# A change to a kernel

A Trainium2 kernel in Tile. Each change is traced through the code before it is run; then its result is given, and at the end why.

## The inputs

From the reference program:

~~~python
D_MODEL = 2048
BATCH = 1
SEQ = 128
DEPTH = 2
DEC_BATCH = 1
DEC_SEQ = 128
PAST_LEN = 128
GRID_W = 64
HEAD_DIM = 128
MLA_HEADS = D_MODEL // (2 * HEAD_DIM)
MLA_Q_LORA = 3 * D_MODEL // 8
MLA_KV_LORA = D_MODEL // 4
MLA_NOPE_DIM = 128
MLA_ROPE_DIM = 64
MLA_V_DIM = 128
GQA_HEADS = D_MODEL // (2 * HEAD_DIM)
GQA_KV_HEADS = 2
DIFF_HEADS = D_MODEL // (2 * HEAD_DIM)
D_FF = ((8 * D_MODEL // 3 + 255) // 256) * 256
CONV_W = 3
ROPE_BASE = 10000.0
EPS = 1e-6
Q_BLOCK = 128
N_EVEN = (DEPTH + 1) // 2
N_ODD = DEPTH // 2
N_IN_AB = MLA_Q_LORA + MLA_KV_LORA + MLA_ROPE_DIM + (GQA_HEADS + 2 * GQA_KV_HEADS) * HEAD_DIM
N_IN_C = DIFF_HEADS * (2 * HEAD_DIM + 2 * HEAD_DIM + 2 * HEAD_DIM)
MLA_SCALE = (MLA_NOPE_DIM + MLA_ROPE_DIM) ** -0.5
HEAD_SCALE = HEAD_DIM ** -0.5
kernel_name = "hybrid_mla_gqa_diffattn_convffn_prefix_dit_step"
~~~

The reference program's inputs, by name, type and shape:

~~~text
x_prompt: float32 [1, 128, 2048]
x_sample: float32 [1, 128, 2048]
cache_mla_ckv: float32 [1, 1, 128, 512]
cache_mla_krope: float32 [1, 1, 128, 64]
cache_gqa_k: float32 [1, 1, 128, 2, 128]
cache_gqa_v: float32 [1, 1, 128, 2, 128]
cache_diff_k: float32 [1, 1, 128, 8, 2, 128]
cache_diff_v: float32 [1, 1, 128, 8, 256]
c: float32 [1, 2048]
c_ctx: float32 [2048]
w_ada: float32 [2, 2048, 12288]
b_ada: float32 [2, 12288]
g_norm_mix: float32 [2, 2048]
g_norm_ffn: float32 [2, 2048]
w_in_ab: float32 [1, 2048, 2880]
g_mla_q: float32 [1, 768]
w_mla_q_up: float32 [1, 768, 1536]
g_mla_kv: float32 [1, 512]
w_mla_kv_up: float32 [1, 512, 2048]
g_gqa_q: float32 [1, 128]
g_gqa_k: float32 [1, 128]
w_out_ab: float32 [1, 2048, 2048]
w_in_c: float32 [1, 2048, 6144]
lambda_q1: float32 [1, 128]
lambda_k1: float32 [1, 128]
lambda_q2: float32 [1, 128]
lambda_k2: float32 [1, 128]
g_diff_sub: float32 [1, 256]
w_out_c: float32 [1, 2048, 2048]
w_ffn_up: float32 [2, 2048, 11264]
w_ffn_conv: float32 [2, 3, 11264]
b_ffn_conv: float32 [2, 11264]
w_ffn_down: float32 [2, 5632, 2048]
g_final: float32 [2048]
~~~

## The kernel

This version passes the check below. Parts that the changes do not touch are left out, as marked.

~~~python
import math
from contextlib import ExitStack
import numpy as np
import concourse.bass as bass
import concourse.tile as tile
from concourse import mybir
from concourse._compat import with_exitstack
F32 = mybir.dt.float32
F32R = mybir.dt.float32r
AF = mybir.ActivationFunctionType
ALU = mybir.AluOpType
AX = mybir.AxisListType
PSUM = bass.MemoryType.PSUM
P = 128
D = 2048
KD = D // P
T = 128
NT = 2 * T
ROW = 2 * NT
SHIFT = 448
NL = 2
GRID_W = 64
EPS = 1e-6
MLA_SCALE = (128 + 64) ** -0.5
HEAD_SCALE = 128 ** -0.5
D_FF = 5632
NFF = D_FF // P
NQ = 2
KQ = NFF // NQ
TB = 16
LAMBDA_INIT = 0.8 - 0.6 * math.exp(-0.3 * 1)
_FIELDS = [
    ("ident", 128), ("ones", 128), ("pick", 32), ("inv", 5), ("mhalf", 16),
    ("rch", 128), ("rsh", 128), ("rcm", 128), ("rsm", 128),
    ("cond", 32), ("bada", NL * 6 * KD),
# ... lines 36 to 39 left out
_AT = {}
# ... lines 41 to 44 left out
NCONST = _n
RATE = {"in0": 0.35, "in": 0.5, "in3": 0.25, "heads": 1.05, "out0": 1.2, "c": 0.65, "outc": 0.65}
FRATE = {"up": 0.7, "down": 1.42}
PEW = {"heads": 1.0, "out0": 1.0, "c": 0.5}
QUIET = [4, 3, 3]
LATE = 3
EARLY = (2, 5, 8, 11, 13)
SENT = (4, 8, 12, 14, 16)
FINE = 4
LAG = 2
AS_MADE = [(c, i - LAG * c) for i in range(KD + 2 * LAG) for c in (2, 1, 0) if 0 <= i - LAG * c < KD]
IN_TURN = ([(c, k) for k in range(12) for c in range(3)] + [(c, k) for c in range(3) for k in range(12, KD)])
LAST_LATE = ([(c, k) for c in range(3) for k in range(8)] + [(c, k) for c in range(3) for k in range(8, 14)]
             + [(c, k) for c in range(3) for k in range(14, KD)])
ROWS = [(0, j, q) for q in range(4) for j in (1, 0)]
ROWS += [(0, j, q) for j in (2, 4, 3) for q in range(4)]
ROWS += [(0, 5, 0)]
ROWS += [(1, 2, 1), (1, 2, 2), (1, 2, 3)]
ROWS += [(1, j, q) for j in (4, 3) for q in range(4)]
ROWS += [(1, 5, 0)]
FEATS = [(0, 5, 1), (0, 5, 2), (0, 5, 3)]
FEATS += [(1, j, q) for j in (1, 0) for q in range(4)]
FEATS += [(1, 2, 0)]
FEATS += [(1, 5, 1), (1, 5, 2), (1, 5, 3)]
RLIMIT = {"ab": 20, "ffn0": 21, "c": 32, "ffn1": 33}
FLIMIT = {"ab": 0, "ffn0": 12, "c": 12, "ffn1": 15}
SUMMED = [22, 24, 26, 28, 31]
INV = {2048: 0, 768: 1, 512: 2, 128: 3, 256: 4}
@with_exitstack
def step_kernel(ctx: ExitStack, tc: tile.TileContext, A: dict):
    nc = tc.nc
    pe, dve, act, pool, sp = nc.tensor, nc.vector, nc.scalar, nc.gpsimd, nc.sync
    keep = ctx.enter_context(tc.tile_pool(name="keep", bufs=1))
    wpool = ctx.enter_context(tc.tile_pool(name="wpool", bufs=3))
    tmp = ctx.enter_context(tc.tile_pool(name="tmp", bufs=2))
    small = ctx.enter_context(tc.tile_pool(name="small", bufs=4))
    pacc = ctx.enter_context(tc.tile_pool(name="pacc", bufs=3, space=PSUM))
    pmisc = ctx.enter_context(tc.tile_pool(name="pmisc", bufs=1, space=PSUM))
    ppool = {}
    def banks(name):
        return tc.tile_pool(name=name, bufs=1, space=PSUM)
    uid = [0]
    def nm(s):
        uid[0] += 1
        return f"{s}_{uid[0]}"
    def T_(pl, shape, tag, dt=F32, bufs=None):
        kw = {} if bufs is None else {"bufs": bufs}
        return pl.tile(shape, dt, tag=tag, name=nm(tag), **kw)
    T_(wpool, [P, 48], "pad", bufs=1)
    cst = T_(keep, [P, NCONST], "cst")
    sp.dma_start(out=cst, in_=A["cst"])
    def C(name):
        a, w = _AT[name]
        return cst[:, a:a + w]
    ident, ones = C("ident"), C("ones")
    def inv(n):
        a = _AT["inv"][0] + INV[n]
        return cst[:, a:a + 1]
    x = T_(keep, [P, KD, NT], "x")
    mod = T_(keep, [P, NL, 6, KD, 2], "mod")
    scl = T_(keep, [P, NL, 2, KD, 2], "scl")
    condw = T_(keep, [P, KD, 32], "condw")
    pool.memset(condw, 0.0)
    act.activation(condw[:, :, 0:2], C("cond").rearrange("p (k r) -> p k r", r=2), AF.Silu)
    def load_cw(l):
        ada["cw"] = T_(keep, [P, 4, 2 * NFF], "convw")
        tc.keep_in_program_order(sp.dma_start(out=ada["cw"], in_=A["wconv"][:, l]))
    chains = []
    def step():
        for g in list(chains):
            if next(g, chains) is chains:
                chains.remove(g)
    def start(g):
        if next(g, chains) is not chains:
            chains.append(g)
    def flush():
        while chains:
            step()
    def stat_init():
        return {"acc": None, "n": 0, "last": None}
    def stat_add(st, src, n, eng=pool):
        st["n"] += 1
        if st["n"] == 1:
            st["acc"] = T_(keep, [P, NT], "sqacc")
            act.activation(st["acc"], src, AF.Square)
            return
        sq = T_(tmp, [P, NT], "sq", bufs=2)
        act.activation(sq, src, AF.Square)
        if st["n"] == n:
            st["last"] = sq
        else:
            eng.tensor_tensor(out=st["acc"], in0=st["acc"], in1=sq, op=ALU.add)
    def rstd(cols, n):
        v = T_(small, [P, 2], "rv")
        at = 0
        for ps in cols:
            w = n // len(cols)
            dve.tensor_scalar(out=v[:, at:at + w], in0=ps, scalar1=EPS, scalar2=None, op0=ALU.add)
            at += w
        r = T_(small, [P, 2], "rr")
        pool.tensor_tensor(out=r[:, :n], in0=v[:, :n], in1=C("mhalf")[:, :n], op=ALU.pow)
        return r
    def bank():
        return T_(pmisc, [P, 512], "misc")
    def att_bank():
        return T_(ppool["att"], [P, 512], "att", bufs=3)
    def stat_rstd(st, width, bank=bank):
        ps = bank()
        for g in range(2):
            t = slice(g * T, (g + 1) * T)
            pe.matmul(ps[:, g:g + 1], st["acc"][:, t], inv(width), start=True, stop=False)
            pe.matmul(ps[:, g:g + 1], st["last"][:, t], inv(width), start=False, stop=True)
        return rstd([ps[:, 0:2]], 2)
    def diagonal(r, cols):
        dg = T_(tmp, [P, 2 * T], "diag", bufs=1)
        for i, c in enumerate(cols):
            dve.tensor_scalar(out=dg[:, i * T:(i + 1) * T], in0=ident, scalar1=r[:, c:c + 1],
                              scalar2=None, op0=ALU.mult)
        return dg
    def spread(dg, cols=(0, 1), bank=bank):
        ps = bank()
        n = len(cols) * T
        pe.matmul(ps[:, :n], ones, dg[:, :n], start=True, stop=True)
        return ps[:, :n]
    def split(out_hi, out_lo, src, pin=lambda i: i):
        pin(act.copy(out_hi, src))
        pin(dve.tensor_tensor(out=out_lo, in0=src, in1=out_hi.bitcast(F32), op=ALU.subtract))
    fine = [False]
    class Weights:
        def __init__(self, src, nblk, per_tile, cycle=0):
            self.src, self.nblk, self.per = src, nblk, per_tile
            self.cycle = cycle
            self.at, self.blocks = 0, []
            self.half = None
        def load(self):
            raw = T_(wpool, [P, 4, 512], "raw").rearrange("p g n -> p (g n)")
            sp.dma_start(out=raw, in_=self.src[self.at])
            self.at += 1
            return raw
        def ahead(self, pin):
            if not self.half:
                self.half = [self.load(), 0]
            raw, lo = self.half
            self.blocks += self.halves(raw, lo, pin)
            self.half = None if lo else [raw, 8]
        def halves(self, raw, lo, pin=lambda i: i):
            wh = T_(wpool, [P, 1024], "wh", F32R, bufs=4)
            wl = T_(wpool, [P, 1024], "wl", F32R, bufs=4)
            for at in range(0, 8, FINE):
                s = slice(at * P, (at + FINE) * P)
                split(wh[:, s], wl[:, s], raw[:, (lo + at) * P:(lo + at + FINE) * P], pin)
            return [(wh[:, b * P:(b + 1) * P], wl[:, b * P:(b + 1) * P]) for b in range(8)]
        def chunk(self):
            while len(self.blocks) < self.nblk:
                if self.half:
                    self.ahead(lambda i: i)
                    continue
                n = self.per
                if self.cycle:
                    n = min(n, self.cycle - self.at * n % (-(-self.cycle // n) * n))
                n *= self.nblk if self.per < TB else 1
                raw = T_(wpool, [P, 4, 512], "raw").rearrange("p g n -> p (g n)")
                sp.dma_start(out=raw[:, :n * P], in_=self.src[self.at, :, :n * P])
                self.at += 1
                n0 = FINE if fine[0] else 8
                for lo in range(0, n, n0):
                    hi = min(lo + n0, n)
                    w = (hi - lo) * P
                    if lo % 8 == 0:
                        wh_ = T_(wpool, [P, 1024], "wh", F32R, bufs=4)
                        wl_ = T_(wpool, [P, 1024], "wl", F32R, bufs=4)
                    at = lo % 8 * P
                    wh, wl = wh_[:, at:at + w], wl_[:, at:at + w]
                    split(wh, wl, raw[:, lo * P:hi * P])
                    for b in range(hi - lo):
                        s = slice(b * P, (b + 1) * P)
                        self.blocks.append((wh[:, s], wl[:, s]))
            out, self.blocks = self.blocks[:self.nblk], self.blocks[self.nblk:]
            return out
    def first_three(W, xh, xl, order, mid=None, fixed=False):
        pin = tc.keep_in_program_order if fixed else lambda i: i
        raws = [W.load() for _ in range(3)]
        ps = [T_(pacc, [P, 512], "acc") for _ in range(3)]
        blocks = {(c, h): W.halves(raws[c], 8 * h) for c, h in ((0, 0), (1, 0), (2, 0), (0, 1))}
        count = [0] * 3
        for n, (c, k) in enumerate(order):
            if mid and n == len(order) // 2:
                mid()
            if (c, k // 8) not in blocks:
                blocks[c, k // 8] = W.halves(raws[c], 8)
            wh, wl = blocks[c, k // 8][k % 8]
# ... lines 236 to 240 left out
        return [p[:, :NT] for p in ps]
    def gemm(blocks, xh, xl, n=NT, first=0, between=None):
        fixed = lambda i: tc.keep_in_program_order(i) if between else i
        ps = T_(pacc, [P, 512], "acc")
        last = len(blocks) - 1
        for i in range(last + 1):
            k = (i + first) % (last + 1)
            wh, wl = blocks[k]
            fixed(pe.matmul(ps[:, :n], wh, xh(k), start=(i == 0), stop=False))
            fixed(pe.matmul(ps[:, :n], wh, xl(k), start=False, stop=False))
            if between and i == (last + 1) // 2:
                between()
            fixed(pe.matmul(ps[:, :n], wl, xh(k), start=False, stop=(i == last)))
        return ps[:, :n]
    ada = {"i": 2, "t": 0, "due": 0.0, "pew": 1.0}
    feat = {"i": 0, "t": 0, "due": 0.0}
    stage = ["ab"]
    pinned = [False]
    done = set()
    later = []
    def load_half(j, h, tag):
        raws = [T_(wpool, [P, 4, 512], tag, **({"bufs": 2} if tag == "araw" else {})) for _ in range(2)]
        for t, raw in enumerate(raws):
            sp.dma_start(out=raw, in_=A["w_ada"][0, j, 0, 2 * h + t])
        return [raw.rearrange("p g n -> p (g n)").rearrange("p (b n) -> p b n", b=8) for raw in raws]
    def half_unit(j, h, raws, pin=lambda i: i):
        ps = T_(ppool["ada"], [P, 512], "ada", bufs=1)
        for k in range(KD):
            g = k % 4
            pin(pe.matmul(ps[32 * g:32 * g + 32, :NT], condw[:, k, :], raws[k // 8][:, k % 8],
                          start=(k < 4), stop=(k >= KD - 4), skip_group_check=True))
        am = T_(tmp, [P, 512], "am", bufs=1)
        act.copy(am[:, :NT], ps[:, :NT])
        pt = T_(ppool["ada"], [P, 512], "ada", bufs=1)
        for b in range(2):
            pe.transpose(pt[:, b * P:(b + 1) * P], am[:, b * P:(b + 1) * P], ident)
        at = slice(2 * h, 2 * h + 2)
        out = mod[:, 0, j, at]
        dve.tensor_reduce(out=out, in_=pt[:, :NT].rearrange("p (b g r) -> p b r g", b=2, g=4)[:, :, 0:2],
                          axis=AX.X, op=ALU.add)
        dve.tensor_tensor(out=out, in0=out, in1=vector("bada", 0, j, 0)[:, at], op=ALU.add)
        if j == 1:
            dve.scalar_tensor_tensor(out=scl[:, 0, 0, at], in0=out, scalar=1.0,
                                     in1=vector("gmix", 0, 0, 0)[:, at], op0=ALU.add, op1=ALU.mult)
        if h == 1:
            done.add((0, j, 0))
    def vector(name, l, j, q):
        at = (l * _AT[name][1] // NL) + j * KD + 4 * q
        return C(name)[:, at:at + 4, None].to_broadcast([P, 4, 2])
    def ada_finish(l, j, q, on_dve):
        got = ada if not on_dve else dict(ada)
        def reduce():
            ps = T_(ppool["ada"], [P, 512], "ada", bufs=1)
            for c in range(2):
                for h in range(2):
                    g = 2 * c + h
                    pe.matmul(ps[32 * g:32 * g + 32, :NT], C("pick"), got["acc"][:, c, h * NT:(h + 1) * NT],
                              start=True, stop=True, skip_group_check=True)
            got["ps"] = ps
        def copy():
            n = NT if on_dve else 512
            am = T_(tmp, [P, 512], "am", bufs=1)
            act.copy(am[:, :n], got["ps"][:, :n])
            got["am"] = am
        def turn(pin=None):
            pt = bank() if pin else T_(ppool["ada"], [P, 512], "ada", bufs=1)
            pin = pin or (lambda i: i)
            for b in range(2 if on_dve else 4):
                pin(pe.transpose(pt[:, b * P:(b + 1) * P], got["am"][:, b * P:(b + 1) * P], ident))
            out = mod[:, l, j, 4 * q:4 * q + 4]
            bias = vector("bada", l, j, q)
            if on_dve:
                two = lambda v: v.rearrange("p (h b) c -> p b c h", b=2)
                dve.tensor_tensor(
                    out=two(out), in1=two(bias), op=ALU.add,
                    in0=pt[:, :NT].rearrange("p (b c h r) -> p b c h r", b=2, c=2, h=2)[:, :, :, :, 0])
            else:
                dve.tensor_reduce(out=out, in_=pt.rearrange("p (b g r) -> p b r g", b=4, g=4)[:, :, 0:2],
                                  axis=AX.X, op=ALU.add)
                dve.tensor_tensor(out=out, in0=out, in1=bias, op=ALU.add)
            scales(l, j, q, out)
        return ([reduce] if on_dve else []) + [copy, turn]
    def scales(l, j, q, out):
        if j in (1, 4):
            dve.scalar_tensor_tensor(out=scl[:, l, j // 4, 4 * q:4 * q + 4], in0=out, scalar=1.0,
                                     in1=vector("gmix" if j == 1 else "gffn", l, 0, q),
                                     op0=ALU.add, op1=ALU.mult)
        done.add((l, j, q))
    def load_row():
        feat["row"] = T_(feat["home"], [P, 2, D], "condb")
        sp.dma_start(out=feat["row"], in_=A["condb"])
        for r in range(2):
            tc.keep_in_program_order(act.activation(feat["row"][:, r], feat["row"][:, r], AF.Silu))
    def feature_step():
        l, j, q = FEATS[feat["i"]]
        t, c = divmod(feat["t"], 2)
        out = mod[:, l, j, 4 * q:4 * q + 4]
        if c == 0:
            feat["raw"] = T_(wpool, [P, 4, 512], "araw", bufs=2)
            sp.dma_start(out=feat["raw"], in_=A["w_ada"][l, j, q, t])
        tc.keep_in_program_order(dve.tensor_tensor_reduce(
            out=T_(feat["pool"], [P, D], "junk"), in1=feat["row"][:, c],
            in0=feat["raw"].rearrange("p g n -> p (g n)"), scale=1.0, scalar=0.0,
            op0=ALU.mult, op1=ALU.add, accum_out=out[:, t, c:c + 1]))
        feat["t"] += 1
        if feat["t"] == 8:
            dve.tensor_tensor(out=out, in0=out, in1=vector("bada", l, j, q), op=ALU.add)
            scales(l, j, q, out)
            feat["i"] += 1
            feat["t"] = 0
    def sum_rows(t, raw, ps=None):
        if t == 0:
            ada["ps"] = ps or T_(ppool["ada"], [P, 512], "ada", bufs=1)
        for g in range(4):
            i = pe.matmul(ada["ps"][32 * g:32 * g + 32, :], condw[:, 4 * t + g, :], raw[:, g],
                          start=(t == 0), stop=(t == 3), skip_group_check=True)
            if pinned[0]:
                tc.keep_in_program_order(i)
    def row_step(until=len(ROWS)):
        if later:
            later.pop(0)()
        if ada["i"] >= until:
            return
        l, j, q = ROWS[ada["i"]]
        t, g = divmod(ada["t"], 4)
        on_dve = ada["i"] in SUMMED
        if on_dve and ada["t"] == 0:
            ada["acc"] = T_(ada["pool"], [P, 2, 512], "aacc", bufs=1)
        if g == 0:
            if ada["i"] < 8 and t % 2:
                ada["raw"] = T_(wpool, [P, 4, 512], "raw")
            else:
                ada["raw"] = T_(wpool, [P, 4, 512], "araw", bufs=2)
            sp.dma_start(out=ada["raw"], in_=A["w_ada"][l, j, q, t])
        raw = ada["raw"]
        if on_dve:
            acc, k = ada["acc"], 4 * t + g
            for c in range(2):
                if k == 0:
                    i = dve.tensor_scalar(out=acc[:, c], in0=raw[:, g], scalar1=condw[:, k, c:c + 1],
                                          scalar2=None, op0=ALU.mult)
                else:
                    i = dve.scalar_tensor_tensor(out=acc[:, c], in0=raw[:, g],
                                                 scalar=condw[:, k, c:c + 1], in1=acc[:, c],
                                                 op0=ALU.mult, op1=ALU.add)
                tc.keep_in_program_order(i)
        elif pinned[0]:
            if g == 1 and t:
                sum_rows(t - 1, ada["last"])
            if g == 3:
                ada["last"] = raw
                if t == 3:
                    last = ada["last"]
                    later.append(lambda: None)
                    later.append(lambda: sum_rows(3, last))
        elif g == 3:
            sum_rows(t, raw)
        ada["t"] += 1
        if ada["t"] == 16:
            later.extend(ada_finish(l, j, q, on_dve))
            ada["i"] += 1
            ada["t"] = 0
    def pump(rows, feats=0.0, until=None):
        until = until or RLIMIT[stage[0]]
        step()
        ada["due"] += rows
        while ada["due"] >= 0.25:
            if ada["i"] >= until and not later:
                ada["due"] = 0.0
                break
            dve_or_none = ada["i"] >= until or ada["i"] in SUMMED
            ada["due"] -= 0.25 if dve_or_none else 0.25 * ada["pew"]
            row_step(until)
        feat["due"] += feats
        while feat["due"] >= 1.0 and feat["i"] < FLIMIT[stage[0]]:
            feat["due"] -= 1.0
            feature_step()
    def ensure(l, j, qs=range(4)):
        for u in [(l, j, q) for q in qs]:
            while u in ROWS and ada["i"] <= ROWS.index(u):
                row_step()
            while u in FEATS and u not in done:
                feature_step()
            while u not in done:
                later.pop(0)()
    def norm_scale(st):
        return spread(diagonal(stat_rstd(st, D), (0, 1)))
    def modulate(hx, rb, l, which, chunks, fixed=False):
        pin = tc.keep_in_program_order if fixed else lambda i: i
        lows = []
        def low(c, h):
            eng = dve if (c % 4 == 0 if fixed else c % 2 == 0) else pool
            pin(eng.tensor_tensor(out=hx[:, c, NT:2 * NT], in0=h, in1=hx[:, c, :NT].bitcast(F32),
                                  op=ALU.subtract))
        for c in chunks:
            h = T_(tmp, [P, NT], "nt", bufs=4)
            pin(dve.tensor_tensor(out=h, in0=x[:, c], in1=rb, op=ALU.mult))
            for g in range(2):
                s = slice(g * T, (g + 1) * T)
                a_ = scl[:, l, which, c, g:g + 1]
                b_ = mod[:, l, 3 * which, c, g:g + 1]
                if g == 0:
                    pin(dve.tensor_scalar(out=h[:, s], in0=h[:, s], scalar1=a_, scalar2=b_,
                                          op0=ALU.mult, op1=ALU.add))
                else:
                    pin(act.activation(h[:, s], h[:, s], AF.Identity, scale=a_, bias=b_))
            pin(act.copy(hx[:, c, :NT], h))
            lows.append((c, h))
            if not fixed or len(lows) > 1:
                low(*lows.pop(0))
        for c, h in lows:
            low(c, h)
    def modulated(st, l, which, W, fixed):
        ensure(l, 3 * which + 1)
        ensure(l, 3 * which)
        while later:
            later.pop(0)()
        u = ROWS[ada["i"]]
        tile_ = lambda t: T_(wpool, [P, 4, 512], "araw", bufs=2)
        def load_tile(t):
            raw = tile_(t)
            sp.dma_start(out=raw, in_=A["w_ada"][u[0], u[1], u[2], t])
            return raw
        raws = [load_tile(0), load_tile(1)]
        hx = T_(keep, [P, KD, ROW], "hx", F32R)
        r = stat_rstd(st, D, att_bank)
        sum_rows(0, raws[0], bank())
        rb = spread(diagonal(r, (0, 1)), bank=att_bank)
        sum_rows(1, raws[1])
        raws += [load_tile(2), load_tile(3)]
        modulate(hx, rb, l, which, range(KD), fixed)
        ada["i"] += 1
        rest = ada_finish(*u, False)
        def last_rows():
            sum_rows(3, raws[3])
            rest[0]()
        def turn():
            rest[1](tc.keep_in_program_order)
        ps = first_three(W, lambda k: hx[:, k, :NT], lambda k: hx[:, k, NT:2 * NT],
                         AS_MADE if fixed else IN_TURN, lambda: sum_rows(2, raws[2]), fixed)
        W.ahead(lambda i: i)
        return hx, ps, [last_rows, turn]
    def residual(ps, l, which, c, st=None):
        for g in range(2):
            s = slice(g * T, (g + 1) * T)
            dve.scalar_tensor_tensor(out=x[:, c, s], in0=ps[:, s],
                                     scalar=mod[:, l, 3 * which + 2, c, g:g + 1],
                                     in1=x[:, c, s], op0=ALU.mult, op1=ALU.add)
        if st is not None:
            stat_add(st, x[:, c], KD)
    def rope(dst, src, heads, half, cn, sn):
        cb = C(cn)[:, None, :].to_broadcast([P, heads, T])
        sn_ = C(sn)
        t = T_(tmp, [P, 2, T], "rope", bufs=1)
        for a in range(0, P, 2 * half):
            lo, hi = slice(a, a + half), slice(a + half, a + 2 * half)
            for to, of in ((hi, lo), (lo, hi)):
                dve.tensor_tensor(out=t[to, :heads], in0=src[of],
                                  in1=sn_[of, None, :].to_broadcast([half, heads, T]), op=ALU.mult)
        dve.tensor_tensor(out=dst, in0=src, in1=cb, op=ALU.mult)
        dve.tensor_tensor(out=dst, in0=dst, in1=t[:, :heads], op=ALU.add)
    def softmax_parts(s, mx, sums, rs, const, p):
        nmx = T_(small, [P, 2], "nmx")
        dve.tensor_reduce(out=mx[:, 0:1], in_=s[:, 0:T], axis=AX.X, op=ALU.max)
        dve.tensor_reduce(out=mx[:, 1:2], in_=s[:, T:3 * T], axis=AX.X, op=ALU.max)
        if rs is None:
            pool.tensor_scalar(out=nmx, in0=mx, scalar1=-const, scalar2=None, op0=ALU.mult)
        else:
            pool.tensor_scalar(out=nmx, in0=mx, scalar1=-1.0, scalar2=None, op0=ALU.mult)
            pool.tensor_tensor(out=nmx, in0=nmx, in1=rs, op=ALU.mult)
        for g, c in ((0, slice(0, T)), (1, slice(T, 3 * T))):
            act.activation(p[:, c], s[:, c], AF.Exp, bias=nmx[:, g:g + 1],
                           scale=const if rs is None else rs[:, g:g + 1],
                           accum_out=sums[:, g:g + 1])
    def transposed(pl, p):
        pt = T_(ppool["att"], [P, 512], "att", bufs=3)
        for b in range(3):
            pe.transpose(pt[:, b * T:(b + 1) * T], p[:, b * T:(b + 1) * T], ident)
        o = T_(pl, [P, 3 * T], "pT", bufs=2)
        act.copy(o, pt[:, :3 * T])
        return o
    def head_ab(pl, pairs, rs, v, hx, c):
        s = T_(ppool["att"], [P, 512], "att", bufs=3)
        for g, ks in ((0, slice(0, T)), (1, slice(T, 3 * T))):
            for i, (q, k) in enumerate(pairs):
                pe.matmul(s[:, ks], q[:, g * T:(g + 1) * T], k[:, ks],
                          start=(i == 0), stop=(i == len(pairs) - 1))
        mx = T_(small, [P, 2], "mx")
        sums = T_(small, [P, 2], "sums")
# ... lines 530 to 538 left out
        o = T_(ppool["att"], [P, 512], "att", bufs=3)
        pe.matmul(o[:, 0:T], v(0), pT[:, 0:T], start=True, stop=True)
        pe.matmul(o[:, T:NT], v(1), pT[:, T:2 * T], start=True, stop=False)
        pe.matmul(o[:, T:NT], v(2), pT[:, 2 * T:], start=False, stop=True)
        split(hx[:, c, :NT], hx[:, c, NT:2 * NT], o[:, :NT])
    def mixer_ab(hx, rb0, st):
        l = 0
        with tc.tile_pool(name="ab", bufs=1) as ab:
            with tc.tile_pool(name="abp", bufs=1) as pj:
                T_(ab, [P, SHIFT // 4], "pad")
                kv_in = T_(ab, [P, 4, 2, 3 * T], "kv_in", F32R)
                ckc = T_(pj, [P, 4, T], "ckc")
                kr = T_(ab, [P, 3 * T], "kr")
                kg = T_(ab, [P, 2, 3 * T], "kg")
                vg = T_(ab, [P, 3, 2, P], "vg")
                def caches():
                    tc.keep_in_program_order(sp.dma_start(out=ckc, in_=A["cache_ckv"]))
                    split(kv_in[:, :, 0, T:2 * T], kv_in[:, :, 1, T:2 * T], ckc)
                    tc.keep_in_program_order(sp.dma_start(out=kr[:, T:2 * T], in_=A["cache_krope"]))
                    tc.keep_in_program_order(sp.dma_start(out=kg[:, :, T:2 * T], in_=A["cache_gqa_k"]))
                    tc.keep_in_program_order(sp.dma_start(out=vg[:, 1], in_=A["cache_gqa_v"]))
                ql = T_(ab, [P, 6, 2 * NT], "ql", F32R)
                qb = T_(ab, [P, 8, NT], "qb")
# ... lines 562 to 597 left out
                def key_rope():
                    act.copy(kr[:, 0:T], pr[:, 10, 0:T])
                    sp.dma_start(out=A["o_krope"], in_=kr[0:64, 0:T])
                    rope(kr[:, None, 2 * T:], pr[:, 10:11, T:], 1, 32, "rcm", "rsm")
                    yield
                def keys(c):
# ... lines 604 to 618 left out
                    if c == 1:
                        sp.dma_start(out=A["o_gqa_k"], in_=kb[:, :, 0:T])
                def values(c):
                    pt = T_(ppool["att"], [P, 512], "att", bufs=3)
                    for g in range(2):
                        pe.transpose(pt[:, g * T:(g + 1) * T], vb[:, c, g * T:(g + 1) * T], ident)
                    act.copy(vg[:, 0, c], pt[:, 0:T])
                    act.copy(vg[:, 2, c], pt[:, T:NT])
                    if c == 1:
                        sp.dma_start(out=A["o_gqa_v"], in_=vg[:, 0])
                    yield
                def finish(c):
# ... lines 631 to 640 left out
                    elif c == 15:
                        start(values(1))
                def part(W, k0, n, first, rate, between=None, **kw):
                    for c in range(23):
                        ps = gemm(W.chunk(), lambda k: hx[:, k0 + k, :NT], lambda k: hx[:, k0 + k, NT:2 * NT])
                        to = pr[:, c] if c < 15 else qb[:, c - 15]
                        if first:
                            act.copy(to, ps)
                        else:
                            dve.tensor_tensor(out=to, in0=to, in1=ps, op=ALU.add)
                        if between:
                            between(c)
                        pump(rate, **kw)
                second = {}
                def second_half(c):
                    if c == 2:
                        second[1] = load_half(1, 1, "araw")
                    elif c == 8:
                        half_unit(1, 1, second[1])
                        second[0] = load_half(0, 1, "araw")
                    elif c == 15:
                        half_unit(0, 1, second[0])
                    elif c > 15:
                        pump(RATE["in0"], until=4)
                for h in range(2):
                    modulate(hx, rb0, 0, 0, range(2 * h, 2 * h + 2))
                    W = Weights(A["w_in_ab"][3 * h:3 * h + 3], 2, 8, cycle=23)
                    if h == 0:
                        part(W, 0, 2, True, 0, second_half)
                    else:
                        part(W, 2, 2, False, RATE["in0"], until=4)
                W = Weights(A["w_in_ab"][6:], 4, 4, cycle=23)
                for q in range(1, 4):
# ... lines 674 to 679 left out
                    if q < 3:
                        part(W, 4 * q, 4, False, RATE["in"], until=2 * (q + 2))
                    else:
                        part(W, 4 * q, 4, False, RATE["in3"], finish)
            with tc.tile_pool(name="abh", bufs=1) as hp:
                ada["pew"] = PEW["heads"]
                o = T_(keep, [P, KD, ROW], "hx", F32R)
                load_cw(0)
                WQ = Weights(A["w_q_up"], 6, 2)
                WK = Weights(A["w_kv_up"], 4, 4)
                qh, qlo = (lambda k: ql[:, k, :NT]), (lambda k: ql[:, k, NT:])
                kh, klo = (lambda k: kv_in[:, k, 0]), (lambda k: kv_in[:, k, 1])
                qn, qr = {}, None
                def gqa_query(h):
                    s2 = T_(tmp, [P, NT], "sq", bufs=2)
                    act.activation(s2, qb[:, h], AF.Square)
                    act.activation(qb[:, h], qb[:, h], AF.Identity, scale=C("gqn"))
                    yield
                    pst = T_(pmisc, [P, 512], "misc")
                    for g in range(2):
                        pe.matmul(pst[:, g:g + 1], s2[:, g * T:(g + 1) * T], inv(128),
                                  start=True, stop=True)
                    r = rstd([pst[:, 0:2]], 2)
                    pool.tensor_scalar(out=rsb[:, h], in0=r[:, 0:2], scalar1=HEAD_SCALE,
                                       scalar2=None, op0=ALU.mult)
                    rope(qb[:, h:h + 1, T:], qb[:, h:h + 1, T:], 1, 64, "rch", "rsh")
                def gqa(h):
                    k = kg[:, h // 4]
                    return head_ab(hp, [(qb[:, h], k)], rsb[:, h], lambda b: vg[:, b, h // 4], o, 8 + h)
                def mla(h, qnh, qrh, knh, vh):
                    half = slice(64 * (h % 2), 64 * (h % 2) + 64)
                    return head_ab(hp, [(qnh, knh), (qrh[half], kr[half])], rsm,
                                   lambda b: vh[:, b], o, h)
                flush()
                start(gqa_query(0))
                for h in range(8):
                    if h % 2 == 0:
                        for i in range(2):
                            ps = gemm(WQ.chunk(), qh, qlo)
                            qn[h + i] = T_(hp, [P, NT], "qn", bufs=4)
                            act.copy(qn[h + i], ps)
                            pump(RATE["heads"])
                        ps = gemm(WQ.chunk(), qh, qlo)
                        ev = T_(tmp, [P, NT], "nt", bufs=4)
                        act.copy(ev, ps)
                        qr = T_(hp, [P, NT], "qr", bufs=2)
                        act.copy(qr[:, 0:T], ev[:, 0:T])
                        rope(qr[:, None, T:], ev[:, None, T:], 1, 32, "rcm", "rsm")
                        pump(RATE["heads"])
                    if h < 7:
                        start(gqa_query(h + 1))
                    start(gqa(h))
                    ps = gemm(WK.chunk(), kh, klo, 3 * T)
                    kn = T_(hp, [P, 3 * T], "kn", bufs=2)
                    act.copy(kn, ps)
                    pump(RATE["heads"])
                    ps = gemm(WK.chunk(), kh, klo, 3 * T)
                    vt = T_(hp, [P, 3 * T], "vt", bufs=2)
                    act.copy(vt, ps)
                    pump(RATE["heads"])
                    def values_and_head(h, vt, *a):
                        pt = T_(ppool["att"], [P, 512], "att", bufs=3)
                        for b in range(3):
                            pe.transpose(pt[:, b * T:(b + 1) * T], vt[:, b * T:(b + 1) * T], ident)
                        vm = T_(hp, [P, 3, P], "vm", bufs=2)
                        act.copy(vm.rearrange("p b d -> p (b d)"), pt[:, :3 * T])
                        yield
                        yield from mla(h, *a, vm)
                    start(values_and_head(h, vt, qn[h], qr, kn))
                flush()
        ensure(l, 2)
        ada["pew"] = PEW["out0"]
        W = Weights(A["w_out_ab"], KD, 1)
        oh, ol = (lambda k: o[:, k, :NT]), (lambda k: o[:, k, NT:2 * NT])
        for c in range(KD):
            fine[0] = c >= KD - QUIET[1]
            residual(gemm(W.chunk(), oh, ol, first=8), l, 0, c, st)
            pump(RATE["out0"] if c < KD - QUIET[1] else 0)
    def mixer_c(cp, hx, W, ready, todo, st):
        l = 1
        lm = T_(cp, [P, 2], "lm")
        la = C("lam")
        dve.tensor_tensor(out=lm, in0=la[:, 0:2], in1=la[:, 2:4], op=ALU.mult)
        ps = att_bank()
        tc.keep_in_program_order(pe.matmul(ps[:, 0:2], ones, lm, start=True, stop=True))
        ex = T_(cp, [P, 2], "ex")
        act.activation(ex, ps[:, 0:2], AF.Exp)
        nlam = T_(cp, [P, 1], "nlam")
        dve.scalar_tensor_tensor(out=nlam, in0=ex[:, 1:2], scalar=-LAMBDA_INIT, in1=ex[:, 0:1],
                                 op0=ALU.add, op1=ALU.subtract)
        xh, xl = (lambda k: hx[:, k, :NT]), (lambda k: hx[:, k, NT:2 * NT])
        product = lambda: ready.pop(0) if ready else gemm(W.chunk(), xh, xl, between=todo.pop(0) if todo else None)
        T_(cp, [P, SHIFT // 4 - 24], "pad")
        o_all = T_(cp, [P, KD, ROW], "oall", F32R)
        def project(h):
            q = T_(cp, [P, 2, NT], "dq", bufs=2)
            k = T_(cp, [P, 2, 3 * T], "dk", bufs=2)
            v = T_(cp, [P, 3, 2 * P], "dv", bufs=2)
            sp.dma_start(out=k[:, :, T:2 * T], in_=A["cache_diff_k"][:, 2 * h:2 * h + 2])
            sp.dma_start(out=v[:, 1], in_=A["cache_diff_v"][:, h])
            quiet = h == 0
            fine[0] = False
            summed = h == 7 and ada["i"] in SUMMED and ada["t"] == 0
            rate = 0 if quiet or summed else RATE["c"]
            for dst, to in ((q, T), (k, 2 * T)):
                for i in range(2):
# ... lines 786 to 788 left out
                    rope(dst[:, i:i + 1, to:], ev[:, None, T:], 1, 64, "rch", "rsh")
                    pump(rate)
            sp.dma_start(out=A["o_diff_k"][:, 2 * h:2 * h + 2], in_=k[:, :, 0:T])
            pt = T_(ppool["att"], [P, 512], "att", bufs=3)
            for i in range(2):
                ev = T_(cp, [P, NT], "dev", bufs=2)
                act.copy(ev, product())
                pump(rate)
                for g in range(2):
                    pe.transpose(pt[:, g * NT + i * P:g * NT + (i + 1) * P],
                                 ev[:, g * T:(g + 1) * T], ident)
            act.copy(v[:, 0], pt[:, 0:NT])
            act.copy(v[:, 2], pt[:, NT:])
            sp.dma_start(out=A["o_diff_v"][:, h], in_=v[:, 0])
            return q, k, v
        def attend(h, q, k, v):
# ... lines 805 to 807 left out
            for j in range(2):
                s = T_(ppool["att"], [P, 512], "att", bufs=3)
                for g, ks in ((0, slice(0, T)), (1, slice(T, 3 * T))):
                    pe.matmul(s[:, ks], q[:, j, g * T:(g + 1) * T], k[:, j, ks],
                              start=True, stop=True)
                p = T_(cp, [P, 3 * T], f"p{j}", bufs=1)
                softmax_parts(s, mx[:, j], sums[:, j], None, HEAD_SCALE, p)
# ... lines 815 to 819 left out
            for g, ks in ((0, slice(0, T)), (1, slice(T, 3 * T))):
                dve.tensor_scalar(out=pj[1][:, ks], in0=pj[1][:, ks], scalar1=nl[:, g:g + 1],
                                  scalar2=None, op0=ALU.mult)
                dve.scalar_tensor_tensor(out=pj[0][:, ks], in0=pj[0][:, ks],
                                         scalar=rec[:, 0, g:g + 1], in1=pj[1][:, ks],
                                         op0=ALU.mult, op1=ALU.add)
            yield
            pT = transposed(cp, pj[0])
            yield
            o = T_(ppool["att"], [P, 512], "att", bufs=3)
            pe.matmul(o[:, 0:NT], pT[:, 0:T], v[:, 0], start=True, stop=True)
            pe.matmul(o[:, NT:], pT[:, T:2 * T], v[:, 1], start=True, stop=False)
            pe.matmul(o[:, NT:], pT[:, 2 * T:], v[:, 2], start=False, stop=True)
            ss = T_(small, [P, 2], "ss")
            on = T_(cp, [P, 2, NT], "on", bufs=1)
# ... lines 835 to 837 left out
            var = T_(small, [P, 2], "var")
            pool.tensor_scalar(out=var, in0=ss, scalar1=1.0 / 256, scalar2=EPS,
                               op0=ALU.mult, op1=ALU.add)
            pool.tensor_tensor(out=var, in0=var, in1=C("mhalf")[:, 0:2], op=ALU.pow)
            pool.tensor_scalar(out=var, in0=var, scalar1=1.0 - LAMBDA_INIT, scalar2=None,
                               op0=ALU.mult)
            for g in range(2):
# ... lines 845 to 859 left out
        W = Weights(A["w_out_c"], KD, 1)
        oh, ol = (lambda k: o_all[:, k, :NT]), (lambda k: o_all[:, k, NT:2 * NT])
# ... lines 862 to 870 left out
    def ffn(hx, W, ready, todo, l, st):
        xh, xl = (lambda k: hx[:, k, :NT]), (lambda k: hx[:, k, NT:2 * NT])
        product = lambda: ready.pop(0) if ready else gemm(W.chunk(), xh, xl, between=todo.pop(0) if todo else None)
        WD = Weights(A["w_down"][l], KQ, TB)
        cw = ada["cw"]
        with tc.tile_pool(name=f"ffn{l}", bufs=1) as fp, banks(f"pffn{l}") as pf:
# ... lines 877 to 913 left out
            def down(gs, q):
                for c in range(KD):
                    quiet = q == NQ - 1 and c >= KD - QUIET[0]
                    fine[0] = quiet
                    ps = gemm(WD.chunk(), lambda k: gs[k][:, :NT], lambda k: gs[k][:, NT:2 * NT])
                    residual(ps, l, 1, c, st if q == NQ - 1 else None)
                    if l == NL - 1 and q == NQ - 1 and c in EARLY:
                        act.activation(x[:, c], x[:, c], AF.Identity, scale=C("gfin")[:, c:c + 1])
                    pump(0, 0 if quiet else FRATE["down"])
# ... lines 923 to 929 left out
    with banks("pab") as ppool["ada"]:
# ... lines 931 to 933 left out
        first = {1: load_half(1, 0, "araw"), 0: load_half(0, 0, "raw")}
        half_unit(1, 0, first[1], tc.keep_in_program_order)
        st = stat_init()
# ... lines 937 to 941 left out
        st = stat_init()
        mixer_ab(hx, rb0, st)
        W = Weights(A["w_up"][0], KD, 1)
        hx, ready, todo = modulated(st, 0, 1, W, False)
    stage[0] = "ffn0"
    st = stat_init()
    ffn(hx, W, ready, todo, 0, st)
    stage[0] = "c"
    with tc.tile_pool(name="cc", bufs=1) as cp, banks("pc") as ppool["ada"]:
        ada["pool"] = cp
        ppool["att"] = ppool["ada"]
        W = Weights(A["w_in_c"], KD, 1)
        hx, ready, todo = modulated(st, 1, 0, W, True)
        load_cw(1)
        st = stat_init()
        ada["pew"] = PEW["c"]
        mixer_c(cp, hx, W, ready, todo, st)
        W = Weights(A["w_up"][1], KD, 1)
        hx, ready, todo = modulated(st, 1, 1, W, True)
    stage[0] = "ffn1"
    st = stat_init()
# ... lines 963 to 976 left out
def _rope_tables(rot_dim):
    n_rows = T // GRID_W
    row = np.repeat(np.arange(n_rows), GRID_W).astype(np.float32)
    col = np.tile(np.arange(GRID_W), n_rows).astype(np.float32)
    n_freq = rot_dim // 4
    freqs = np.float32(10000.0) ** (-np.arange(n_freq, dtype=np.float32) / np.float32(n_freq))
    ang = np.concatenate([row[:, None] * freqs, col[:, None] * freqs], axis=-1).astype(np.float32)
    c, s = np.cos(ang).T, np.sin(ang).T
    reps = P // rot_dim
    return (np.concatenate([c, c] * reps).astype(np.float32),
            np.concatenate([s, -s] * reps).astype(np.float32))
def _feat(v):
    v = v.reshape(*v.shape[:-1], -1, P)
    return np.moveaxis(v, -1, 0)
def _blocks(w, order, per_tile):
    k, m = w.shape
    w = w.reshape(k // P, P, m // P, P)[:, :, order]
    w = w.transpose(2, 1, 0, 3)
    n = len(order)
    w = w.reshape(n // per_tile, per_tile, P, k).transpose(0, 2, 1, 3)
    return np.ascontiguousarray(w.reshape(n // per_tile, P, per_tile * k))
def _tiles(*chunks):
    b = np.concatenate([c.reshape(len(c), P, -1, P).swapaxes(1, 2).reshape(-1, P, P) for c in chunks])
    return b.reshape(-1, TB, P, P).swapaxes(1, 2).reshape(-1, P, TB * P)
def _layout(i):
# ... lines 1002 to 1005 left out
    f["inv"] = np.tile(np.array([1 / n for n in INV], np.float32), (P, 1))
# ... lines 1007 to 1059 left out
_OUTS = {
# ... lines 1061 to 1063 left out
def kernel(**inputs):
# ... lines 1065 to 1068 left out
    A = {}
    for n, a in arrays.items():
        A[n] = nc.dram_tensor(n, a.shape, F32, kind="ExternalInput").ap()
    for n, s in _OUTS.items():
        A[n] = nc.dram_tensor(n, s, F32, kind="ExternalOutput").ap()
# ... lines 1074 to 1087 left out
~~~

## The check

Each version is built for the chip and then run in the instruction-level simulator with its race detector on. The run must end, and the outputs must be finite and agree with the reference within bounds. A version can fail by a data race, a semaphore race, a deadlock, NaN or inf, wrong values, a read of memory that it has not written, or a refusal by the build. The simulator fills memory that was never written with NaN and refuses most reads of bytes that still belong to an earlier tile. Tile gives a tile its slot at its first write; tiles of one tag take their slots in the order in which the code first writes them, while other ready work may be reordered; a deadlock over slots is found when the kernel is built.

## Change 1, to the kernel above

~~~diff
--- before.py
+++ after.py
@@ -69,6 +69,8 @@
 RLIMIT = {"ab": 20, "ffn0": 21, "c": 32, "ffn1": 33}
 FLIMIT = {"ab": 0, "ffn0": 12, "c": 12, "ffn1": 15}
 SUMMED = [22, 24, 26, 28, 31]
+BESIDE = ([], [])
+SIDE = {"heads": 1.2, "out0": 1.25}
 INV = {2048: 0, 768: 1, 512: 2, 128: 3, 256: 4}
 @with_exitstack
 def step_kernel(ctx: ExitStack, tc: tile.TileContext, A: dict):
@@ -287,14 +289,16 @@
     def vector(name, l, j, q):
         at = (l * _AT[name][1] // NL) + j * KD + 4 * q
         return C(name)[:, at:at + 4, None].to_broadcast([P, 4, 2])
-    def ada_finish(l, j, q, on_dve):
+    def ada_finish(l, j, q, on_dve, acc=None):
         got = ada if not on_dve else dict(ada)
+        if acc is not None:
+            got["acc"] = acc
         def reduce():
             ps = T_(ppool["ada"], [P, 512], "ada", bufs=1)
             for c in range(2):
                 for h in range(2):
                     g = 2 * c + h
-                    pe.matmul(ps[32 * g:32 * g + 32, :NT], C("pick"), got["acc"][:, c, h * NT:(h + 1) * NT],
+                    pe.matmul(ps[32 * g:32 * g + 32, :NT], C("pick"), got["acc"][c][:, h * NT:(h + 1) * NT],
                               start=True, stop=True, skip_group_check=True)
             got["ps"] = ps
         def copy():
@@ -356,6 +360,41 @@
                           start=(t == 0), stop=(t == 3), skip_group_check=True)
             if pinned[0]:
                 tc.keep_in_program_order(i)
+    side = {"units": [], "k": 0, "due": 0.0, "rate": 0.0, "then": []}
+    def sum_block(acc, block, k):
+        for c in range(2):
+            if k == 0:
+                i = dve.tensor_scalar(out=acc[c], in0=block, scalar1=condw[:, k, c:c + 1],
+                                      scalar2=None, op0=ALU.mult)
+            else:
+                i = dve.scalar_tensor_tensor(out=acc[c], in0=block, scalar=condw[:, k, c:c + 1],
+                                             in1=acc[c], op0=ALU.mult, op1=ALU.add)
+            tc.keep_in_program_order(i)
+    def side_step():
+        if side["then"]:
+            side["then"].pop(0)()
+            return
+        if not side["units"]:
+            return
+        u = side["units"][0]
+        k = side["k"]
+        block = T_(side["pool"], [P, 512], "block", bufs=2)
+        sp.dma_start(out=block, in_=A["w_ada"][u[0], u[1], u[2], k // 4][:, k % 4])
+        sum_block(side["acc"], block, k)
+        side["k"] = (k + 1) % KD
+        if k == KD - 1:
+            side["then"] = ada_finish(*u, True, side["acc"])
+            side["units"].pop(0)
+    def side_start(name, units, pool_, acc):
+        side.update(units=[ROWS[u] for u in units], pool=pool_, acc=acc, rate=SIDE[name], due=0.0)
+    def side_pump():
+        side["due"] += side["rate"]
+        while side["due"] >= 1.0:
+            side["due"] -= 1.0
+            side_step()
+    def side_flush():
+        while side["units"] or side["then"]:
+            side_step()
     def row_step(until=len(ROWS)):
         if later:
             later.pop(0)()
@@ -365,7 +404,8 @@
         t, g = divmod(ada["t"], 4)
         on_dve = ada["i"] in SUMMED
         if on_dve and ada["t"] == 0:
-            ada["acc"] = T_(ada["pool"], [P, 2, 512], "aacc", bufs=1)
+            acc = T_(ada["pool"], [P, 2, 512], "aacc", bufs=1)
+            ada["acc"] = [acc[:, 0], acc[:, 1]]
         if g == 0:
             if ada["i"] < 8 and t % 2:
                 ada["raw"] = T_(wpool, [P, 4, 512], "raw")
@@ -374,16 +414,7 @@
             sp.dma_start(out=ada["raw"], in_=A["w_ada"][l, j, q, t])
         raw = ada["raw"]
         if on_dve:
-            acc, k = ada["acc"], 4 * t + g
-            for c in range(2):
-                if k == 0:
-                    i = dve.tensor_scalar(out=acc[:, c], in0=raw[:, g], scalar1=condw[:, k, c:c + 1],
-                                          scalar2=None, op0=ALU.mult)
-                else:
-                    i = dve.scalar_tensor_tensor(out=acc[:, c], in0=raw[:, g],
-                                                 scalar=condw[:, k, c:c + 1], in1=acc[:, c],
-                                                 op0=ALU.mult, op1=ALU.add)
-                tc.keep_in_program_order(i)
+            sum_block(ada["acc"], raw[:, g], 4 * t + g)
         elif pinned[0]:
             if g == 1 and t:
                 sum_rows(t - 1, ada["last"])
@@ -403,6 +434,7 @@
     def pump(rows, feats=0.0, until=None):
         until = until or RLIMIT[stage[0]]
         step()
+        side_pump()
         ada["due"] += rows
         while ada["due"] >= 0.25:
             if ada["i"] >= until and not later:
@@ -417,7 +449,7 @@
             feature_step()
     def ensure(l, j, qs=range(4)):
         for u in [(l, j, q) for q in qs]:
-            while u in ROWS and ada["i"] <= ROWS.index(u):
+            while u in ROWS and u not in done and ada["i"] <= ROWS.index(u):
                 row_step()
             while u in FEATS and u not in done:
                 feature_step()
@@ -455,6 +487,8 @@
         ensure(l, 3 * which)
         while later:
             later.pop(0)()
+        if which and not l:
+            ada["i"] += len(BESIDE[0]) + len(BESIDE[1])
         u = ROWS[ada["i"]]
         tile_ = lambda t: T_(wpool, [P, 4, 512], "araw", bufs=2)
         def load_tile(t):
@@ -712,11 +746,12 @@
                                    lambda b: vh[:, b], o, h)
                 flush()
                 start(gqa_query(0))
+                side_start("heads", BESIDE[0], hp, [o[:, c].bitcast(F32) for c in (7, 15)])
                 for h in range(8):
                     if h % 2 == 0:
                         for i in range(2):
                             ps = gemm(WQ.chunk(), qh, qlo)
-                            qn[h + i] = T_(hp, [P, NT], "qn", bufs=4)
+                            qn[h + i] = T_(hp, [P, NT], "qn", bufs=3)
                             act.copy(qn[h + i], ps)
                             pump(RATE["heads"])
                         ps = gemm(WQ.chunk(), qh, qlo)
@@ -746,15 +781,21 @@
                         yield
                         yield from mla(h, *a, vm)
                     start(values_and_head(h, vt, qn[h], qr, kn))
+                    if h == 5:
+                        side_flush()
                 flush()
         ensure(l, 2)
         ada["pew"] = PEW["out0"]
         W = Weights(A["w_out_ab"], KD, 1)
         oh, ol = (lambda k: o[:, k, :NT]), (lambda k: o[:, k, NT:2 * NT])
-        for c in range(KD):
-            fine[0] = c >= KD - QUIET[1]
-            residual(gemm(W.chunk(), oh, ol, first=8), l, 0, c, st)
-            pump(RATE["out0"] if c < KD - QUIET[1] else 0)
+        with tc.tile_pool(name="abo", bufs=1) as abo:
+            acc = T_(abo, [P, 2, 512], "aacc")
+            side_start("out0", BESIDE[1], abo, [acc[:, 0], acc[:, 1]])
+            for c in range(KD):
+                fine[0] = c >= KD - QUIET[1]
+                residual(gemm(W.chunk(), oh, ol, first=8), l, 0, c, st)
+                pump(RATE["out0"] if c < KD - QUIET[1] else 0)
+            side_flush()
     def mixer_c(cp, hx, W, ready, todo, st):
         l = 1
         lm = T_(cp, [P, 2], "lm")
~~~

### Trace

1. Hunks in order.
- Constants: `BESIDE = ([], [])` and `SIDE` are added.
- `ada_finish` gains `acc=None` and indexes `got["acc"][c][:, ...]`.
- `side`, `sum_block`, `side_step`, `side_start`, `side_pump` and `side_flush` are added. They name the tag "block" and an `sp.dma_start`.
- `row_step`: `ada["acc"]` becomes a two-entry list, and the DVE loop becomes `sum_block(ada["acc"], raw[:, g], 4 * t + g)`.
- `pump` calls `side_pump()`.
- `ensure` gains `u not in done`.
- `modulated` adds the two lengths to `ada["i"]`.
- Heads: `side_start` on `o[:, 7]` and `o[:, 15]`, tag "qn" goes from 4 to 3 slots, and a flush follows h == 5.
- Output projection: wrapped in pool "abo" with a [P, 2, 512] tile of tag "aacc", plus start and flush.

2. Does the side machinery ever emit an instruction? `side_start` builds `units=[ROWS[u] for u in units]`, and both entries of `BESIDE` are empty, so `units` is [] both times. `side["then"]` starts as [] and is set only after a unit is processed.
- Before heads the rate is 0.0, so `side["due"]` stays 0.
- In heads, the first pump makes it 1.2, `side_step` runs once, finds `then` empty and `units` empty, and returns; 0.2 is left. The second pump gives 1.4, and again one empty call.
- The rate of 1.25 set for "out0" stays on through ffn and c. Each `while` ends because 1.0 is subtracted before the call.
- `side_flush` tests two empty lists and ends at once.
No "block" tile, DMA or DVE instruction comes from this path. The DMA slice and the accumulators placed in `o` are therefore never exercised.

3. Do the arguments of the heads `side_start` do harm while they are evaluated? `o` is `[P, KD, ROW]` F32R with KD = 16, so indices 7 and 15 are in range. `.bitcast(F32)` between two 4-byte types is the same form as `out_hi.bitcast(F32)` in `split`. Taking a view issues no instruction. A tile gets its slot at its first write, so `o` still takes the "hx" slot at the first `split` in `head_ab`, and its order against the old `hx` is unchanged.

4. The summed rows, which really run (indices 22, 24, 26, 28, 31). Old: `acc[:, c]` of a [P, 2, 512] tile. New: the list `[acc[:, 0], acc[:, 1]]`.
- k = 0: `tensor_scalar` writes `acc[0]` and `acc[1]` with `condw[:, 0, 0:1]` and `condw[:, 0, 1:2]`.
- k = 7 (t = 1, g = 3): the multiply-add reads and writes each half.
- k = 15: the last pair of adds, then `ada["t"]` reaches 16.
Operands, pinning and order match the removed loop. Every element of each half is written at k = 0 before it is read.

5. Is the list what `reduce` expects? `ada_finish(l, j, q, on_dve)` leaves `acc` as None, so `got = dict(ada)` holds the list. For c = 1, h = 1 it forms `got["acc"][1][:, 256:512]`, the same bytes as the old `[:, 1, 256:512]`. The dict copy is shallow, but the next summed row binds a new list instead of changing the old one. The call `ada_finish(*u, False)` in `modulated` never takes the `reduce` step.

6. `ensure`: can the new condition end the stepping early? It matters only if u is in `done` while `ada["i"] <= ROWS.index(u)`. A row enters `done` in `scales`, from a `turn` that `row_step` queues in the same call that increments `ada["i"]`. In `modulated` the increment comes before `ada_finish` too. The half units add (0, 1, 0) and (0, 0, 0), indices 0 and 1, while `ada["i"]` starts at 2. No such state arises. The step in `modulated` adds 0 + 0.

7. "qn" with three slots is the real change. Could `act.copy(qn[h + i], ps)` need a slot whose reader comes later? Writes are qn[0] and qn[1] at h = 0, then qn[2] and qn[3] at h = 2, and so on. With three slots, qn[n] replaces qn[n-3]. The reader of qn[h] is the score matmul pair in `head_ab`, reached after the first `yield` of `values_and_head`.
- h = 0: `start(values_and_head(0, ...))` runs up to that yield. h = 1: the pump after the first WK gemm calls `step()`, which emits the score matmuls reading qn[0].
- h = 1 end: `values_and_head(1)` starts. h = 2: qn[2] takes the third slot, and the pump after it emits the reads of qn[1]. Then qn[3] takes the slot of qn[0], whose reads were emitted during h = 1.
- h = 4: qn[4] replaces qn[1], read at the first pump of h = 2. qn[5] replaces qn[2], read at the first pump of h = 3.
- h = 6: qn[6] replaces qn[3], read at the first pump of h = 4. qn[7] replaces qn[4], read during h = 5.

8. Are there other readers of an old qn in `head_ab`? Its tail is partly left out, but that function receives q only in `pairs`, and the printed loop over `pairs` makes the score matmuls before the omitted lines. The later printed part uses `v` and `pT`. What the left-out lines do with `pairs` is not visible, and nothing printed suggests a use. By h = 2's second write even a later segment of head 0 would have had several pumps: the second of h = 1 and the first of h = 2.

9. Can the slot wait close a cycle through an accumulator bank? The copy into qn[3] drains a "acc" bank and waits for PE to finish head 0's score matmuls. Those need an "att" bank, `kn` and `qr[half]`, all written earlier in the code. They come before qn[3]'s gemm in the code and depend on nothing after it. The semaphores come from the release dependency, so the overwrite is ordered after PE's completed read; neither a cycle nor a race remains.

10. Space. "abh" loses NT × 4 = 1024 bytes per partition; later tags move by a multiple of 1024, so alignment holds. "abo" asks for 2 × 512 × 4 = 4096 bytes, after the `with` blocks of "ab", "abp" and "abh" have closed. `kv_in` alone in "ab" was 4 × 2 × 384 × 4 = 12288 bytes, so the new pool fits in what was released.

11. Is a tile that nobody writes a fault? `acc` in "abo" is neither written nor read. The kernel already makes tiles of that kind under tag "pad" in wpool, "ab" and cp, and here no reader exists that could meet NaN or another tile's bytes. The loop body inside the new `with` is the same, and its `stat_add`, `gemm` and `pump` calls draw on pools that are still open. "abo" closes before `modulated` and ffn.

12. Weighing. Apart from helpers that emit nothing, the change is a neutral refactor of the summed rows plus one fewer "qn" slot. The riskiest access is the write of qn[3] over qn[0]. It is closed by the pump after the first WK gemm of h = 1, whose `step()` emits `pe.matmul(s[:, ks], q[:, g * T:(g + 1) * T], ...)` before that write. The forecast is that the check is passed; the small remainder lies in the omitted lines of `head_ab` and in how the builder places the shifted pools.

Verdict before the run: it passes the check (chance of passing: 95 in 100).

### Result

The version passed the check.

## Why change 1 passed

A near version deadlocked:

~~~text
DeadlockException: Deadlock detected!
Tile araw_615_3248 (needed by I-3249, InstDMACopy from kernel.py::414) is waiting for a slot of tag 'araw' of pool 'wpool' (bufs=2); all of that tag's slots are held by araw_588_3128, araw_595_3165.
Tile ada_612_3229 (needed by I-3230, InstMatmult from kernel.py::301) is waiting for a slot of tag 'ada' of pool 'pab' (bufs=1); all of that tag's slots are held by ada_562_3034.
Tile block_661_3445 (needed by I-3446, InstDMACopy from kernel.py::382) is waiting for a slot of tag 'block' of pool 'abh' (bufs=2); all of that tag's slots are held by block_634_3340, block_656_3414.
[cut]
~~~

From that version to this one:

~~~diff
--- before.py
+++ after.py
@@ -67,8 +67,8 @@
 FEATS += [(1, 2, 0)]
 FEATS += [(1, 5, 1), (1, 5, 2), (1, 5, 3)]
-RLIMIT = {"ab": 17, "ffn0": 21, "c": 32, "ffn1": 33}
+RLIMIT = {"ab": 20, "ffn0": 21, "c": 32, "ffn1": 33}
 FLIMIT = {"ab": 0, "ffn0": 12, "c": 12, "ffn1": 15}
 SUMMED = [22, 24, 26, 28, 31]
-BESIDE = ([17, 18], [19])
+BESIDE = ([], [])
 SIDE = {"heads": 1.2, "out0": 1.25}
 INV = {2048: 0, 768: 1, 512: 2, 128: 3, 256: 4}
~~~

The new side stream could most easily have broken the build, and `BESIDE = ([], [])` keeps it inert. `side["units"]` is empty at both starts, so `side_step` returns before it makes a "block" tile, a DMA or an `ada_finish`.

The near version put rows 17 and 18 beside the heads and row 19 beside the output projection, with `RLIMIT` 17 for "ab". Its build found I-3446, the DMA of `block`, waiting on two held "block" slots. I-3230, the matmul in `reduce`, was waiting for the single "ada" bank, held by ada_562_3034. I-3249, the row stream's DMA, was waiting on two held "araw" slots. So two streams shared one "ada" bank while pinned DVE sums fed one of them. Which instruction should have freed ada_562_3034 is in the cut part; an unfinished accumulation or evacuation is likely.

What does change in emitted work is "qn" at three slots. It holds because qn[0]'s score matmuls are emitted by the first pump of h = 1, before qn[3] is written at h = 2. The deciding rule, slots taken in first-write order with a cycle refused at build, comes from the check and the message.

The trace in hindsight. The forecast was right. Step 2 decided it: both lists are empty, so no side work is emitted. Step 7 closed the one live risk, the reuse distance of three in "qn"; its trips recount correctly. Step 8 rested partly on left-out lines of `head_ab`, and step 12 left open that code and the placement of the shifted pools; the pass settles both for the build and the simulator, not for a chip. The trace noted that the side path emits nothing and did not analyse how the side stream and the row stream would contend for the one "ada" bank, which this version did not require.

To carry over. When a change adds a second work stream behind a list of units, first check whether the list is empty. If it is not, follow every single-slot tag both streams take, here "ada" and "am", together with the pinned instructions between each one's first write and its release.
